# A change to a kernel

A Trainium2 kernel in raw Bass. Each change is traced through the code before it is run; then its result is given, and at the end why.

## The inputs

From the reference program:

~~~python
D_MODEL = 2048
BATCH = 1
SEQ = 512
DEPTH = 1
DEC_BATCH = 8
DEC_SEQ = 8
PAST_LEN = 2048
PAGE_SIZE = 128
D_MIX = D_MODEL
W_A = D_MIX // 2
W_B = D_MIX - W_A
HD_A = 128
H_A = W_A // HD_A
CHUNK = 128
H_B = 8
DV_B = W_B // H_B
DH_B = DV_B // 2
D_IN = 2 * W_A + 3 * W_B
D_FF = (11 * D_MODEL) // 4
CONV_W = 3
Q_BLOCK = 128
EPS = 1e-6
SPARE_NUM = 5
SPARE_DEN = 4
kernel_name = 'hymba_gmlp_diffattn_convffn_step'
_drawn_inputs = setup_inputs
def setup_inputs(seed: int = 0) -> dict:
    key = jax.random.key(seed)
    ks = jax.random.split(key, 26)
    n_pages = PAST_LEN // PAGE_SIZE
    n_phys = (DEC_BATCH * n_pages * SPARE_NUM) // SPARE_DEN
    f32 = jnp.float32
    nrm = lambda k, shape, s: jax.random.normal(k, shape, f32) * s
    gain = lambda k, n: 1.0 + 0.05 * jax.random.normal(k, (DEPTH, n), f32)
    perm = jax.random.permutation(ks[5], n_phys)[:DEC_BATCH * n_pages]
    return {
        'x_prompt': nrm(ks[0], (BATCH, SEQ, D_MODEL), 1.0),
        'x_sample': nrm(ks[1], (DEC_BATCH, DEC_SEQ, D_MODEL), 1.0),
        'cache_k': nrm(ks[2], (DEPTH, n_phys, PAGE_SIZE, H_B, DV_B), 1.0),
        'cache_v': nrm(ks[3], (DEPTH, n_phys, PAGE_SIZE, H_B, DV_B), 1.0),
        'state_conv': nrm(ks[4], (DEPTH, DEC_BATCH, CONV_W - 1, 2 * D_FF), 1.0),
        'page_table': perm.reshape(DEC_BATCH, n_pages).astype(jnp.int32),
        'g_pre_mix': gain(ks[6], D_MODEL),
        'w_in': nrm(ks[7], (DEPTH, D_MODEL, D_IN), D_MODEL ** -0.5),
        'g_v_a': 1.0 + 0.05 * jax.random.normal(ks[8], (DEPTH, H_A, HD_A), f32),
        'w_s': nrm(ks[9], (DEPTH, H_A, CHUNK, CHUNK), CHUNK ** -0.5),
        'b_s': 1.0 + 0.1 * jax.random.normal(ks[10], (DEPTH, H_A, CHUNK), f32),
        'lam_q1': nrm(ks[11], (DEPTH, DH_B), 0.1),
        'lam_k1': nrm(ks[12], (DEPTH, DH_B), 0.1),
        'lam_q2': nrm(ks[13], (DEPTH, DH_B), 0.1),
        'lam_k2': nrm(ks[14], (DEPTH, DH_B), 0.1),
        'g_subln': gain(ks[15], DV_B),
        'w_out': nrm(ks[16], (DEPTH, D_MIX, D_MODEL), D_MIX ** -0.5),
        'g_post_mix': gain(ks[17], D_MODEL),
        'g_pre_ffn': gain(ks[18], D_MODEL),
        'w_up': nrm(ks[19], (DEPTH, D_MODEL, 2 * D_FF), D_MODEL ** -0.5),
        'w_conv': nrm(ks[20], (DEPTH, CONV_W, 2 * D_FF), CONV_W ** -0.5),
        'b_conv': nrm(ks[21], (DEPTH, 2 * D_FF), 0.02),
        'w_down': nrm(ks[22], (DEPTH, D_FF, D_MODEL), D_FF ** -0.5),
        'g_post_ffn': gain(ks[23], D_MODEL),
    }
def setup_inputs(seed=0):
    import zlib
    import numpy as np
    out = dict(_drawn_inputs(seed))
    spreads = {}
    factors = {'b_conv': 3.502}
    for name, (base, spread) in spreads.items():
        noise = np.random.default_rng([zlib.crc32(name.encode()), seed]).standard_normal(out[name].shape)
        drawn = base * np.exp(spread * noise) if base else spread * noise
        out[name] = __import__('jax').numpy.asarray(drawn.astype(out[name].dtype))
    for name, factor in factors.items():
        out[name] = (out[name] * factor).astype(out[name].dtype)
    return out
~~~

## The kernel

This version passes the check below. Parts that the changes do not touch are left out, as marked.

~~~python
import numpy as np
import concourse.bass as bass
from concourse import mybir
P = 128
ALU = mybir.AluOpType
ACT = mybir.ActivationFunctionType
AX = mybir.AxisListType
F32 = mybir.dt.float32
F32R = mybir.dt.float32r
I32 = mybir.dt.int32
D = 2048
SEQ = 512
DB, DT = 8, 8
NS = DB * DT
T = SEQ + NS
TH = T // 2
KD = D // P
# ... lines 18 to 23 left out
KF = FF // P
GRP = 4
ROUNDS = KF // GRP
EPS = 1e-6
# ... lines 28 to 33 left out
U_QK, U_V, U_HEADS, U_OUT, U_FFN = 0, 8, 12, 44, 76
IN0, IN1 = 2, 11
HK = KD // 2
OPS = 7
SLOTS = 3
A11, A12, A21, A22 = range(4)
O_A11, O_S1, O_S3, O_S2, O_A12, O_A22, O_S4 = range(OPS)
B12 = OPS
OP_ORDER = (O_A11, O_S1, O_S3, O_S2, O_A12, O_A22, O_S4)
EDGE_ORDER = (O_A11, O_S1, O_A12, O_S3, O_S2, O_A22, O_S4)
FORMS = (O_A11, O_A12, B12, O_S4, O_S1, O_S3, O_S2, O_A22)
FIRST_USE = ((0, A11), (0, A12), (0, A21), (0, A22), (1, A11), (1, A21), (1, A12), (1, A22))
U_END = U_FFN + 2 * KD
U_WIDE = U_OUT + 6
DN_GROUPS = ((0, 4, None), (4, 7, None), (7, 11, 0), (7, 11, 1))
IN_UNITS = 4 * (IN1 - IN0)
UNITS = U_FFN + 2 * 2 * KF + KF * KD // 8 + IN_UNITS
# ... lines 51 to 56 stand in the diff
MIX_SEQ = (*range(H - 1), KD - 2, KD - 1, *range(H - 1, KD - 2))
FIRST_UNITS = {1: 1, 3: 2}
SSQ_COL = 256
PSLOTS = 8
C_PRE, C_POST, C_FFN, C_LAST = 0, 16, 32, 48
C_VA, C_SUB, C_B, C_W = 64, 72, 73, 73 + 2 * KF
C_MASK = C_W + 3 * 2 * KF
C_SEL = C_MASK + DT
C_ALL = C_SEL + 2
# ... lines 66 to 75 left out
def seq(n, o):
    return OPS * (n - 1) + ops_of(n).index(o)
# ... lines 78 to 83 left out
def in_seq(n, o):
    return OPS * (n - IN0) + in_order(n).index(o)
# ... lines 86 to 93 left out
class Chain:
    def __init__(self, eng, sem, base, per=0, j=0):
        self.eng, self.sem, self.base, self.per, self.j, self.c = eng, sem, base, per, j, 0
    def link(self, ins):
        self.c += 1
        ins.then_inc(self.sem, 1)
        self.eng.wait_ge(self.sem, self.base + self.c + (self.per * self.j if self.per else 0))
    def close(self, n):
        assert self.c == n, (self.c, n)
def build(nc, xT, wstream, kpages, vpages, state, ptab, consts, lams, wsT, wblk, bs,
# ... lines 104 to 111 left out
    def sb(name, shape, dt=F32, at=None):
        size = int(np.prod(shape[1:])) * 4
        size = (size + 31) // 32 * 32
        if at is None:
            off = top[0]
            top[0] += size
        else:
            off = at[0]
            at[0] += size
            at[1] = max(at[1], at[0])
        return nc.alloc_sbuf_tensor_at(name, shape, dt, offset=off)
# ... lines 123 to 128 left out
    cs = sb("cs", [P, C_ALL])
# ... lines 130 to 132 left out
    R = sb("R", [P, T])
# ... lines 134 to 140 left out
    xraw = sb("xraw", [P, KD, T], at=a)
    t_hi = nc.alloc_sbuf_tensor_at("t_hi", [P, 4, HK, TH], F32R, offset=free0)
    t_sums = nc.alloc_sbuf_tensor_at("t_sums", [P, 4, HK, TH], F32, offset=a[0])
# ... lines 144 to 148 left out
    iu3 = sb("iu3", [P, TH], at=b)
    b_at = b[0]
    qst = [sb(f"qst{t}", [P, DB, 32], at=b) for t in range(2)]
    kns = sb("kns", [P, DB, H, DT], at=b)
# ... lines 153 to 162 stand in the diff
    kT = sb("kT", [P, SEQ], at=c)
    qb = sb("qb", [P, H, 32], at=c)
    knew = sb("knew", [P, H, DT], at=c)
# ... lines 166 to 171 left out
    S = sb("S", [P, PAGES * P + DT], at=c)
# ... lines 173 to 209 left out
        return nc.alloc_sbuf_tensor_at(name, [P, UNIT], dt, offset=w_at + q * UNIT * 4)
# ... lines 211 to 229 left out
    assert d[1] <= mix_at and max(ro) + 2 * HK * TH * 4 <= mix_at
    early = nc.alloc_sbuf_tensor_at("early", [P, H - 1, T], F32, offset=free0)
    assert (H - 1) * T <= PSLOTS // 2 * H * P
    mix = nc.alloc_sbuf_tensor_at("mix", [P, KD, T], F32, offset=mix_at)
    f = [mix_at, 0]
    p1 = [nc.alloc_sbuf_tensor_at(f"p1_{i}", [P, TH], F32, offset=R_at + i * TH * 4) for i in range(2)]
# ... lines 236 to 238 left out
    assert f[0] <= mix_at + HK * T * 4
# ... lines 240 to 244 left out
    y = nc.alloc_sbuf_tensor_at("y", [P, KD, T], F32, offset=free0)
# ... lines 246 to 250 left out
    sql = sb("sql", [P, 2, T], at=t_)
    accl = sb("accl", [P, T], at=t_)
    for z in (a, b, b2, c, d, f, g, t_):
        assert z[1] <= TOP, z
    pb = nc.alloc_psum_tensor("pb", [P, 8, 512], F32)
    def sem(name):
        return nc.alloc_semaphore(name)
    w_landed = [sem(f"w_landed{i}") for i in range(RAW + 2)]
    w_hi, w_lo, w_used = sem("w_hi"), sem("w_lo"), sem("w_used")
    lam_landed = sem("lam_landed")
    c_landed, p_landed, ready = sem("c_landed"), sem("p_landed"), sem("consts_ready")
    x_landed = [sem(f"rows_landed{i}") for i in range(len(X_PARTS))]
# ... lines 263 to 268 stand in the diff
    s_stored = sem("sample_k_stored")
    z_stored = [sem(f"head_stored{t}") for t in range(2)]
    t_sum, t_hid, t_lod = (sem(x) for x in ("x_form_sum", "x_form_hi", "x_form_lo"))
    v_evac, vT_ready, vt_evac = sem("v_evac"), sem("vT_ready"), sem("vt_evac")
    v_stored = [sem("v_stored0"), sem("v_stored1")]
    pg_landed = [sem(f"pages_landed{i}") for i in range(PSLOTS // 2)]
    pg_used = sem("pages_used")
    hq_landed, sq_landed, hv_landed, sv_landed, g_landed, b_landed = (sem(x) for x in (
# ... lines 277 to 282 left out
    s = {n: sem(n) for n in names_h}
    m_landed = [sem(f"operand_landed{i}") for i in range(4)]
    m_hi, m_lo, m_acc, m_copied, m_sq = (sem(x) for x in (
        "mix_hi", "mix_lo", "out_acc", "out_copied", "out_sq"))
    h_tmp, h_done, h_sq, h_acc, h_sum = (sem(x) for x in ("h_scaled", "h_done", "h_sq", "h_acc", "h_summed"))
    h_stored = [sem(f"h_stored{i}") for i in range(4)]
    u_landed = [sem(f"unit_landed{q}") for q in range(4)]
    u_half = sem("first_half_used")
    u_hi, u_lo, u_sum, u_used = (sem(x) for x in ("unit_hi", "unit_lo", "unit_sum", "unit_used"))
    f_scaled, f_raw, f_hi, f_lo = (sem(x) for x in ("ffn_scaled", "ffn_sums", "ffn_hi", "ffn_lo"))
    st_landed, st_in, hist_cp, ub_zero = (sem(x) for x in ("state_landed", "state_in", "hist_out", "ub_zero"))
    p1_done, u2_done, u3_done, c11_done, c12_done, c21_done, c22_done = (sem(x) for x in (
        "p1_copied", "u2_done", "u3_done", "c11_done", "c12_done", "c21_done", "c22_done"))
    tap2, tap1, cv_done, gelu_done, gv_done = (sem(x) for x in (
        "tap2_done", "tap1_done", "conv_done", "gelu_done", "gv_done"))
    g_stored = [sem(f"g_stored{i}") for i in range(2)]
    hist_stored = sem("hist_stored")
    gd_landed = m_landed
    g_hi, g_lo = sem("g_hi"), sem("g_lo")
    dn_ready, dn_done = sem("down_ready"), sem("down_added")
    y_tmp, y_done, y_stored, ssq_mm = (sem(x) for x in ("y_scaled", "y_done", "y_stored", "ssq_mm"))
    v, sc, pl, te, sy = nc.vector, nc.scalar, nc.gpsimd, nc.tensor, nc.sync
    def halves(ap):
        return ap.rearrange("p (c n) -> p c n", c=2)
# ... lines 307 to 313 left out
    def w_split_hi(base, c, per=0, j=0):
        u = base + c
        sc.wait_ge(w_landed[c % RAW], 16 * ((u + 4) // RAW + 1) + (16 * (per // RAW) * j if per else 0))
        sc.wait_ge(w_used, u + 1 + (per * j if per else 0))
        sc.activation(wh[:, c % HL, :], wraw[:, c % RAW, :], ACT.Copy).then_inc(w_hi, 1)
    def w_split_lo(base, c, per=0, j=0):
        pl.wait_ge(w_hi, base + c + 5 + (per * j if per else 0))
        pl.tensor_tensor(wl[:, c % HL, :], wraw[:, c % RAW, :], wh[:, c % HL, :].bitcast(F32),
                         ALU.subtract).then_inc(w_lo, 1)
    def unit_mm(bank, base, c, hi, lo, k0, nk, first, last, col=0, per=0, j=0, k_sem=None):
        te.wait_ge(w_lo, base + c + 1 + (per * j if per else 0))
        slot = c % HL
        for kt in range(nk):
            if k_sem is not None:
                te.wait_ge(k_sem, k0 + kt + 1)
# ... lines 329 to 342 left out
    def tile_out(bank):
        return pb[:, bank:bank + 2, 0:TH]
# ... lines 345 to 359 left out
    def wait_past(eng, sem_, n):
        if type(n) is not int or n > 0:
            eng.wait_ge(sem_, n)
# ... lines 363 to 374 left out
    def head_loads(eng, q, j):
        wait_past(eng, s["pscore_ready"], 4 * j)
        q.dma_start(qT[:], zq_d[bass.ds(j, 1), :, 0:SEQ].rearrange("a p n -> (a p) n")).then_inc(hq_landed, 16)
        q.dma_start(kT[:], k_out[bass.ds(j, 1), :, 0:SEQ].rearrange("a p n -> (a p) n")).then_inc(hq_landed, 16)
        wait_past(eng, s["snew_ready"], j)
        q.dma_start(qb[:].rearrange("p h n -> p (h n)"),
                    qs_d[:, bass.ds(j, 1), :].rearrange("p a n -> p (a n)")).then_inc(sq_landed, 16)
        q.dma_start(knew[:].rearrange("p h n -> p (h n)"),
                    ks_d[:, bass.ds(j, 1), :].rearrange("p a n -> p (a n)")).then_inc(sq_landed, 16)
    def gate_loads(eng, q, j):
        wait_past(eng, s["gm_ready"], j)
        q.dma_start(ws[:], wsT[bass.ds(j, 1)].rearrange("a p n -> (a p) n")).then_inc(g_landed, 16)
        q.dma_start(wb[:], wblk[bass.ds(j, 1)].rearrange("a p n -> (a p) n")).then_inc(g_landed, 16)
# ... lines 388 to 392 left out
    def bias_load(eng, q, j):
        wait_past(eng, s["ao_sample"], j)
        q.dma_start(bsb[:], bs[bass.ds(j, 1), :].to_broadcast([P, P])).then_inc(b_landed, 16)
    block = nc.Block().__enter__()
    @block.sync
    def _(sp):
# ... lines 399 to 403 left out
        for q, (k0, k1) in enumerate(X_PARTS):
            sp.dma_start(xraw[:, k0:k1, :], xT[:, k0:k1, :]).then_inc(x_landed[q], 16)
            if q == 0:
                sp.dma_start(cs[:], consts).then_inc(c_landed, 16)
# ... lines 408 to 438 left out
        for n in range(IN0, IN1):
            if n + 1 < IN1:
                sp.wait_ge(u_lo, in_seq(n, O_S1) + 1)
# ... lines 442 to 449 left out
            if n + 1 < IN1:
                sp.wait_ge(u_sum, 4 * (n - IN0) + 4)
                in_load(n + 1, A11)
                sp.wait_ge(u_lo, in_seq(n, O_A22) + 1)
# ... lines 454 to 462 left out
        sp.wait_ge(u_lo, in_seq(IN1 - 1, O_S1) + 1)
# ... lines 464 to 478 left out
        sp.wait_ge(u_used, IN_OPS)
        for n in range(8):
            page(n, 0)
# ... lines 482 to 491 stand in the diff
                page(n, j)
            if type(j) is int and j == 0:
                sp.wait_ge(v_stored[0], 16 * H)
                sp.wait_ge(v_stored[1], 16 * H)
                token_loads(sp, sy, 0)
# ... lines 497 to 513 left out
        def raw_part(t, k0, k1, n0, n1):
            return xo[:, t, 1, k0:k1, n0:n1].bitcast(F32)
# ... lines 516 to 565 left out
        for n in range(1, KF):
# ... lines 567 to 575 left out
            if n + 1 < KF:
                sp.wait_ge(u_sum, 4 * IN_N + 4 * n)
                up_load(n + 1, A11)
                sp.wait_ge(u_lo, at(n, O_A22) + 1)
# ... lines 580 to 586 left out
        def down_load(q):
# ... lines 588 to 591 left out
            else:
                sp.wait_ge(u_lo, at(KF - 1, {A21: O_S1, A22: O_A22, A12: O_S4}[DN_RAW[q]]) + 1)
# ... lines 594 to 625 left out
        def y_store(half, k):
            sp.wait_ge(y_done, KD * half + k + 2)
            sp.dma_start(y_out[:, k:k + 2, TH * half:TH * (half + 1)], y[:, k:k + 2, TH * half:TH * (half + 1)]
# ... lines 629 to 643 left out
    def _(act):
        def first_split_hi(u):
            act.wait_ge(w_landed[u % RAW], 16 * (u // RAW + 1))
            sc.activation(wh[:, u, :], wraw[:, u % RAW, :], ACT.Copy).then_inc(w_hi, 1)
        first_split_hi(0)
# ... lines 649 to 656 stand in the diff
                sc.activation(xh[:, k, :], xraw[:, k, :], ACT.Copy, scale=cs[:, C_PRE + k:C_PRE + k + 1]
# ... lines 658 to 672 stand in the diff
            if o == O_A11:
                act.wait_ge(u_landed[A11], 16 * i + 16)
            elif o == O_A12:
                act.wait_ge(u_landed[A12], 16 * i + 16)
            elif o == O_A22:
                act.wait_ge(u_landed[A22], 16 * i + 16)
            else:
                act.wait_ge(u_sum, 4 * i + {O_S3: 1, O_S1: 2, O_S2: 3, O_S4: 4}[o])
            if q < SLOTS:
                act.wait_ge(w_used, U_QK + 6 + q)
            else:
                act.wait_ge(u_used, q - SLOTS + 1)
# ... lines 685 to 692 stand in the diff
        def in_p1(n):
            act.wait_ge(u_used, in_seq(n, O_A11) + 1)
            wait_past(act, u2_done, n - IN0)
            sc.activation(ip1[:], prod(n, O_A11), ACT.Copy).then_inc(p1_done, 1)
        def sample_cols(h):
            t = h % 2
            act.wait_ge(q_evac, h + 1)
            act.wait_ge(pool_c, 2)
            wait_past(act, z_stored[t], 48 * (h // 2))
            for z in range(2):
                o = 2 * DT * t + DT * z
                sc.activation(qst[t][DH * z:DH * z + DH, :, o:o + DT],
                              zt[t][0][DH * z:DH * z + DH, SEQ:T].rearrange("p (b n) -> p b n", b=DB),
                              ACT.Copy).then_inc(smp, 1)
# ... lines 707 to 727 stand in the diff
            for q in range(3):
                in_hi(n, o_[q])
            in_p1(n)
            in_hi(n, o_[3])
            in_hi(n, o_[4])
            if n <= H:
                sample_cols(n - 1)
            in_hi(n, o_[5])
            in_hi(n, o_[6])
        for u in range(U_V, U_V + 4):
# ... lines 738 to 742 left out
            sc.activation(wh[:, u % HL, :], wraw[:, u % RAW, :], ACT.Copy).then_inc(w_hi, 1)
        for c in range(4):
            w_split_hi(U_V, c)
        def batch(j, first=False, last=False):
            wait_past(act, s["spv_ready"], j)
            def copy_scores(g_):
                act.wait_ge(pg_used, 2 * PAGES * j + 4 * g_ + 4)
                sc.activation(S[:, SEQ * g_:SEQ * (g_ + 1)], pb[:, 2 + g_ % 2, :], ACT.Copy
                              ).then_inc(s["st_copied"], 1)
            def p_exp(g_):
# ... lines 753 to 756 left out
                sc.activation(W[:, o:o + n], pb[:, 6, 0:n], ACT.Exp, scale=SCALE, bias=pneg[:, 0:1],
                              accum_out=psm[:, 2 * g_:2 * g_ + 1]).then_inc(s["pexp_done"], 1)
                wait_past(act, s["pw_done"], 4 * j + g_)
                sc.activation(E2[:, 0:n], pb[:, 7, 0:n], ACT.Exp, scale=SCALE, bias=pneg[:, 1:2],
# ... lines 761 to 787 left out
            sc.activation(vq[:], vg[:], ACT.Square).then_inc(s["vsq_ready"], 1)
            wait_past(act, s["vaT_ready"], j)
            act.wait_ge(c_landed, 16)
            sc.activation(vaT[:], vg[:], ACT.Copy, scale=cs[:, bass.ds(C_VA + j, 1)]).then_inc(s["va_gained"], 1)
# ... lines 792 to 825 left out
        def mix_hi(t, k):
# ... lines 827 to 832 left out
            if k == KD - 1:
                act.wait_ge(s["b_done"], H)
                n = TH if t == 0 else SEQ - TH
                ins = sc.activation(xo[:, t, 0, k, 0:n], po[:, TH * t:TH * t + n], ACT.Copy)
                if t:
                    act.wait_ge(s["bs_done"], DB)
                    ins = sc.activation(xo[:, t, 0, k, n:TH], bsmp[:, H - 1, :], ACT.Copy)
            else:
                ins = sc.activation(xo[:, t, 0, k, :], mix_raw(t, k), ACT.Copy)
# ... lines 842 to 869 left out
        def fill_hi(o):
            i = FORMS.index(o)
            for c_ in range(2):
                k0, k1 = 4 * c_, 4 * c_ + 4
# ... lines 874 to 950 left out
        def conv_tap2(n, t):
# ... lines 952 to 962 left out
            sc.activation(cv[t][:, 0:NC_], ubs[n % 2][t][:, 2:UB], ACT.Identity,
                          scale=cs[:, C_W + 4 * KF + f_:C_W + 4 * KF + f_ + 1],
                          bias=cs[:, C_B + f_:C_B + f_ + 1]).then_inc(tap2, 1)
        def p1_copy(n):
# ... lines 967 to 970 left out
            sc.activation(p1[n % 2][:], prod(n, O_A11), ACT.Copy).then_inc(p1_done, 1)
# ... lines 972 to 1007 left out
        def down_hi(q):
# ... lines 1009 to 1013 left out
            sc.activation(uh[dn_slot(q)][:], ua[DN_RAW[q % 4]][:], ACT.Copy).then_inc(u_hi, 1)
        def g_split_hi(grp, k):
# ... lines 1016 to 1018 left out
            sc.activation(gh_[:, k, :], gl_[:, k, :].bitcast(F32), ACT.Copy).then_inc(g_hi, 1)
        act.wait_ge(u_used, at(KF - 1, O_S1) + 1)
        for k in range(KD):
            if k == HK:
                act.wait_ge(u_used, at(KF - 1, O_S3) + 1)
# ... lines 1024 to 1039 left out
        for k in range(KD):
            g_split_hi(2, k)
            down_hi(36 + k)
        for q in range(52, 60):
# ... lines 1044 to 1050 stand in the diff
            sc.activation(sql[:, k % 2, cols], y[:, k, cols], ACT.Square).then_inc(y_sq, 1)
        for half in range(2):
            for mm in range(KD // 2):
                for q in range(60 + 32 * half + 4 * mm, min(64 + 32 * half + 4 * mm, len(DN_ORDER))):
                    down_hi(q)
                if half and mm == 0:
                    root(0, 0, 6)
                for k in range(2 * mm, 2 * mm + 2):
                    y_square(half, k)
        root(1, 2, 7)
    @block.gpsimd
    def _(pool):
# ... lines 1063 to 1068 left out
        pl.tensor_tensor(wl[:, 0, :], wraw[:, 0, :], wh[:, 0, :].bitcast(F32), ALU.subtract).then_inc(w_lo, 1)
        pool.wait_ge(w_hi, 2)
        pl.tensor_tensor(wl[:, 1, :], wraw[:, 1, :], wh[:, 1, :].bitcast(F32), ALU.subtract).then_inc(w_lo, 1)
        for u in range(2, 4):
            pool.wait_ge(w_hi, u + 1)
            pl.tensor_tensor(wl[:, u, :], wraw[:, u % RAW, :], wh[:, u, :].bitcast(F32),
                             ALU.subtract).then_inc(w_lo, 1)
        pl.memset(qst[0][:], 0.0)
        pl.memset(qst[1][:], 0.0).then_inc(pool_c, 1)
        for c in range(4):
            w_split_lo(U_QK, c)
        pool.dma_start(ptab_sb[:], ptab).then_inc(p_landed, 16)
        for u in range(U_V, U_V + 4):
            pool.wait_ge(w_hi, u + 1)
            pl.tensor_tensor(wl[:, u % HL, :], wraw[:, u % RAW, :], wh[:, u % HL, :].bitcast(F32),
                             ALU.subtract).then_inc(w_lo, 1)
# ... lines 1085 to 1110 left out
        for u in range(U_OUT + 4, U_FFN):
            pool.wait_ge(w_hi, u + 1)
            pl.tensor_tensor(wl[:, u % HL, :], out_raw(u), wh[:, u % HL, :].bitcast(F32),
                             ALU.subtract).then_inc(w_lo, 1)
# ... lines 1115 to 1137 left out
        for q in range(len(DN_ORDER)):
# ... lines 1139 to 1144 left out
            pl.tensor_tensor(ul[dn_slot(q)][:], ua[DN_RAW[q % 4]][:], uh[dn_slot(q)][:].bitcast(F32),
                             ALU.subtract).then_inc(u_lo, 1)
    @block.vector
    def _(dve):
        dve.wait_ge(c_landed, 16)
        ch = Chain(dve, dve_c, 0)
# ... lines 1151 to 1162 stand in the diff
                dve.wait_ge(x_hi, k + 1)
# ... lines 1164 to 1179 stand in the diff
            return t_sums[:, T_FORM[o], 4 * c_:4 * c_ + 4, :]
        def t_split_lo(o):
            i = (O_S1, O_S3, O_S2, O_A22).index(o)
            for c_ in range(2):
                dve.wait_ge(t_hid, 2 * i + c_ + 1)
# ... lines 1185 to 1202 stand in the diff
        ch.link(v.tensor_tensor(lt[:, 0:1], lt[:, 3:4], lt[:, 2:3], ALU.subtract))
# ... lines 1204 to 1209 stand in the diff
        def plain_evac(n, base):
            bank_ = 4 * (n % 2)
            tile_done(dve, base, 0)
            v.tensor_tensor(halves(zt[n % 2][0][:]), tile_out(bank_), Rh, ALU.mult).then_inc(q_evac, 1)
            tile_done(dve, base, 2)
            v.tensor_tensor(halves(zt[n % 2][1][:]), tile_out(bank_ + 2), Rh, ALU.mult).then_inc(k_evac, 1)
        def in_lo(n, o):
            q = in_seq(n, o)
            dve.wait_ge(u_hi, q + 1)
            src = {O_A11: A11, O_S1: A21, O_S3: A11, O_S2: A11, O_A12: A12, O_A22: A22, O_S4: A12}[o]
            v.tensor_tensor(il[q % SLOTS][:], ia[src][:], ih[q % SLOTS][:].bitcast(F32),
                            ALU.subtract).then_inc(u_lo, 1)
        def in_s3(n):
            dve.wait_ge(u_landed[A21], 16 * (n - IN0) + 16)
            dve.wait_ge(u_lo, in_seq(n, O_A11) + 1)
            v.tensor_tensor(ia[A11][:], ia[A11][:], ia[A21][:], ALU.subtract).then_inc(u_sum, 1)
        def in_s1(n):
            dve.wait_ge(u_landed[A22], 16 * (n - IN0) + 16)
            dve.wait_ge(u_sum, 4 * (n - IN0) + 1)
            v.tensor_tensor(ia[A21][:], ia[A21][:], ia[A22][:], ALU.add).then_inc(u_sum, 1)
        def in_s2(n):
            dve.wait_ge(u_lo, in_seq(n, O_S3) + 1)
            v.tensor_tensor(ia[A11][:], ia[A22][:], ia[A11][:], ALU.subtract).then_inc(u_sum, 1)
        def in_s4(n):
            dve.wait_ge(u_sum, 4 * (n - IN0) + 3)
            dve.wait_ge(u_lo, in_seq(n, O_A12) + 1)
            v.tensor_tensor(ia[A12][:], ia[A12][:], ia[A11][:], ALU.subtract).then_inc(u_sum, 1)
# ... lines 1237 to 1245 left out
        def in_u(n):
            i = n - IN0
            dve.wait_ge(u_used, in_seq(n, O_S2) + 1)
            dve.wait_ge(p1_done, i + 1)
            v.tensor_tensor(iu2[:], ip1[:], prod(n, O_S2), ALU.add).then_inc(u2_done, 1)
            dve.wait_ge(u2_done, i + 1)
            v.tensor_tensor(iu3[:], iu2[:], prod(n, O_S3), ALU.add).then_inc(u3_done, 1)
        def in_c22(n):
            dve.wait_ge(u3_done, n - IN0 + 1)
            z_free(n)
            v.tensor_tensor(half_z(n, 1, 1), iu3[:], prod(n, O_S1), ALU.add).then_inc(c22_done, 1)
        def in_c21(n):
            dve.wait_ge(u_used, in_seq(n, O_A22) + 1)
            v.tensor_tensor(half_z(n, 1, 0), iu2[:], prod(n, O_A22), ALU.add).then_inc(c21_done, 1)
        def in_c11(n):
            dve.wait_ge(u_used, in_seq(n, O_A12) + 1)
            v.tensor_tensor(half_z(n, 0, 0), prod(n, O_A12), Rt[0], ALU.mult).then_inc(c11_done, 1)
        def in_c12(n):
            dve.wait_ge(u_used, in_seq(n, O_S4) + 1)
            v.tensor_tensor(half_z(n, 0, 1), iu2[:], prod(n, O_S4), ALU.add).then_inc(c12_done, 1)
        def in_k(n):
            dve.wait_ge(c22_done, n - IN0 + 1)
            dve.wait_ge(c21_done, n - IN0 + 1)
            v.tensor_tensor(zt[n % 2][1][:], zt[n % 2][1][:], R[:], ALU.mult).then_inc(k_evac, 1)
        def in_q(n):
            dve.wait_ge(c11_done, n - IN0 + 1)
            dve.wait_ge(c12_done, n - IN0 + 1)
            v.tensor_tensor(half_z(n, 0, 1), half_z(n, 0, 1), Rt[1], ALU.mult).then_inc(q_evac, 1)
        def vt_copy(i, banks, col):
            dve.wait_ge(vT_ready, i + 1)
            for t in range(2):
                wait_past(dve, v_stored[t], 32 * i)
                if i == 0 and t == 0:
                    dve.wait_ge(s_stored, 16)
                    for z in range(2):
                        dve.wait_ge(z_stored[z], 48 * H // 2)
# ... lines 1282 to 1291 stand in the diff
        plain_evac(1, U_QK + 4)
        in_lo(IN0, O_S3)
# ... lines 1294 to 1299 stand in the diff
        in_u(IN0)
        in_c22(IN0)
        in_lo(IN0, O_S4)
# ... lines 1303 to 1339 left out
        NCH = 31
        def batch(j):
            ch = Chain(dve, dve_c, base, NCH, j)
            def combine(g_):
# ... lines 1344 to 1349 left out
                v.scalar_tensor_tensor(out=W[:, o:o + n], in0=E2[:, 0:n], scalar=prs[:, 1:2], in1=W[:, o:o + n],
                                       op0=ALU.mult, op1=ALU.add).then_inc(s["pw_done"], 1)
# ... lines 1352 to 1365 left out
            def p_max(g_):
# ... lines 1367 to 1373 left out
                v.tensor_scalar(pneg[:], pmx[:], -SCALE, None, ALU.mult).then_inc(s["pneg_ready"], 1)
# ... lines 1375 to 1463 left out
        for t in range(2):
            for i, k in enumerate(MIX_SEQ):
                dve.wait_ge(m_hi, KD * t + i + 1)
                hk, lk = xo[:, t, 0, k, :], xo[:, t, 1, k, :]
                if k == KD - 1:
                    n = TH if t == 0 else SEQ - TH
                    ins = v.tensor_tensor(lk[:, 0:n], po[:, TH * t:TH * t + n], hk[:, 0:n].bitcast(F32), ALU.subtract)
                    if t:
                        ins = v.tensor_tensor(lk[:, n:TH], bsmp[:, H - 1, :], hk[:, n:TH].bitcast(F32), ALU.subtract)
                else:
                    raw = (early[:, k, TH * t:TH * (t + 1)] if k < H - 1 else
                           ao[:, TH * t:TH * (t + 1)] if k == KD - 2 else lk.bitcast(F32))
                    ins = v.tensor_tensor(lk, raw, hk.bitcast(F32), ALU.subtract)
# ... lines 1477 to 1511 left out
        def fill_sum(o, c_):
            k0, k1 = 4 * c_, 4 * c_ + 4
            out = raw_of[o][:, k0:k1, :]
            if o == O_S1:
                dve.wait_ge(f_scaled, 2 * KD)
                dve.wait_ge(w_used, U_END)
                ins = v.tensor_tensor(out, view(0, 1, k0, k1), view(0, 0, k0, k1), ALU.subtract)
            elif o == O_S3:
                ins = v.tensor_tensor(out, view(1, 1, k0, k1), view(0, 1, k0, k1), ALU.subtract)
            elif o == O_S2:
                dve.wait_ge(f_raw, 3 + c_)
                ins = v.tensor_tensor(out, raw_of[O_S3][:, k0:k1, :], view(0, 0, k0, k1), ALU.add)
            else:
                dve.wait_ge(f_raw, 5 + c_)
                dve.wait_ge(u_used, IN_OPS + 2)
                ins = v.tensor_tensor(out, view(1, 0, k0, k1), raw_of[O_S2][:, k0:k1, :], ALU.subtract)
            ins.then_inc(f_raw, 1)
        def fill_lo(o, c_):
            i = FORMS.index(o)
            k0, k1 = 4 * c_, 4 * c_ + 4
# ... lines 1532 to 1570 left out
        for c_ in range(2):
            fill_lo(O_A11, c_)
        out_acc(1, 13)
        for c_ in range(2):
# ... lines 1575 to 1586 left out
        for c_ in range(2):
# ... lines 1588 to 1590 left out
        for c_ in range(2):
# ... lines 1592 to 1654 left out
        def gate(n):
# ... lines 1656 to 1661 left out
            v.tensor_tensor(by_seq(gv[n % 2][:, SEQ:T]), cs_[0], cs_[1], ALU.mult).then_inc(gv_done, 1)
# ... lines 1663 to 1720 left out
        def g_split_lo(grp, k):
            dve.wait_ge(g_hi, (0, 16, 28)[grp] + k + 1)
            gh_, gl_ = (gbh, gbl) if grp == 1 else (xl, xh)
            v.tensor_tensor(gl_[:, k, :], gl_[:, k, :].bitcast(F32), gh_[:, k, :].bitcast(F32),
                            ALU.subtract).then_inc(g_lo, 1)
# ... lines 1726 to 1732 left out
        gate(KF - 1)
        def add_squares(half, k):
            cols = slice(TH * half, TH * (half + 1))
            dve.wait_ge(y_sq, KD + KD * half + k + 1)
# ... lines 1737 to 1743 stand in the diff
                dve.wait_ge(u_used, UP_OPS + dn_last(grp, m // 2) + 1)
            else:
                dve.wait_ge(dn_ready, KD // 2 * grp + m // 2 + 1)
            half = DN_GROUPS[grp][2]
            if half is None:
                ym, out = halves(y[:, m, :]), tile_out(2 * (m % 4))
            else:
                ym, out = y[:, m, TH * half:TH * (half + 1)], pb[:, 2 * (m % 4) + half, 0:TH]
            if grp == 0:
                v.tensor_copy(ym, out).then_inc(dn_done, 1)
            else:
                v.tensor_tensor(ym, ym, out, ALU.add).then_inc(dn_done, 1)
        def y_two(half, k):
            cols = slice(TH * half, TH * (half + 1))
            dve.wait_ge(r_landed[k // 4], 48)
            for q in range(k, k + 2):
                v.tensor_tensor(y[:, q, cols], y[:, q, cols], R[:, cols], ALU.mult).then_inc(y_tmp, 1)
            for q in range(k, k + 2):
                dve.wait_ge(y_tmp, KD * half + q + 1)
                v.scalar_tensor_tensor(out=y[:, q, cols], in0=y[:, q, cols], scalar=cs[:, C_LAST + q:C_LAST + q + 1],
                                       in1=hres[:, q, cols], op0=ALU.mult, op1=ALU.add).then_inc(y_done, 1)
# ... lines 1765 to 1774 left out
        for half in range(2):
            for m in range(KD):
                if m:
                    add_squares(half, m - 1)
                down_sum(2 + half, m)
                if half and m == 2:
                    recip(0, 6)
                if half and 3 <= m < 11:
# ... lines 1783 to 1787 left out
    def _(pe):
        pe.wait_ge(ready, 2)
        def sum_squares(bank, *parts):
            for p, (landed, count, tile) in enumerate(parts):
                pe.wait_ge(landed, count)
                for n in range(2):
                    m = te.matmul(pb[:, bank + n, 0:TH], ones[:], tile[:, n * TH:(n + 1) * TH],
                                  start=(p == 0), stop=(p == len(parts) - 1))
            m.then_inc(ssq_mm, 1)
# ... lines 1797 to 1803 stand in the diff
        def in_op(n, o):
            i, q = n - IN0, in_seq(n, o)
            pe.wait_ge(u_lo, q + 1)
# ... lines 1807 to 1811 left out
            elif o == O_S1:
# ... lines 1813 to 1816 left out
            elif o == O_S3:
# ... lines 1818 to 1821 left out
            elif o == O_S2:
# ... lines 1823 to 1828 left out
            elif o == O_A22:
# ... lines 1830 to 1836 left out
            for k in range(HK):
                whk, wlk = h_[:, k * P:(k + 1) * P], l_[:, k * P:(k + 1) * P]
                if o in T_FORM:
                    f_ = T_FORM[o]
                    if n == IN0 and k % 4 == 0:
                        pe.wait_ge(t_lod, 2 * (O_S1, O_S3, O_S2, O_A22).index(o) + k // 4 + 1)
                    xhk, xlk = t_hi[:, f_, k, :], t_lo[:, f_, k, :]
                else:
                    kk, half = {O_A11: (k, 0), O_A12: (HK + k, 0), O_S4: (HK + k, 1)}[o]
# ... lines 1846 to 2027 left out
        def half_sums(bank_, *parts):
            for p_, (landed, count, tile) in enumerate(parts):
                pe.wait_ge(landed, count)
                m = te.matmul(pb[:, bank_, 0:TH], ones[:], tile, start=p_ == 0, stop=p_ == len(parts) - 1)
            m.then_inc(ssq_mm, 1)
# ... lines 2033 to 2077 left out
        def h_sums(k0, k1):
            for k in range(k0, k1):
# ... lines 2080 to 2082 left out
                m.then_inc(ssq_mm if k == KD - 1 else h_sum, 1)
# ... lines 2084 to 2086 left out
        pe.wait_ge(sq_root, 3)
        h_sums(0, 4)
        pe.wait_ge(sq_root, 4)
# ... lines 2090 to 2095 left out
        pe.wait_ge(sq_root, 5)
        def up_op(n, o):
# ... lines 2098 to 2117 left out
            for k in range(HK):
                if n == 1 and k % 4 == 0:
                    pe.wait_ge(f_lo, 2 * FORMS.index(o) + k // 4 + 1)
# ... lines 2121 to 2129 left out
        def down_op(q, grp, mm, r):
            r0, r1, half = DN_GROUPS[grp]
            gh_, gl_ = (gbh, gbl) if grp == 1 else (xl, xh)
            pe.wait_ge(u_lo, UP_OPS + q + 1)
            for a in range(2):
# ... lines 2135 to 2138 left out
                for kk in range(GRP):
# ... lines 2140 to 2144 left out
                    for n in range(2) if half is None else (half,):
# ... lines 2146 to 2154 left out
        for q, (grp, mm, r) in enumerate(DN_ORDER):
            if q in (0, 4):
                for done in (c11_done, c12_done, c21_done):
                    pe.wait_ge(done, IN_N + KF - 1 + q // 4)
# ... lines 2159 to 2166 stand in the diff
def _tiles(w):
    return w.reshape(w.shape[0] // P, P, w.shape[1] // P, P).transpose(2, 0, 1, 3)
def _units(tiles):
    n = tiles.shape[0]
# ... lines 2171 to 2234 left out
~~~

## The check

Each version is built for the chip and then run in the instruction-level simulator with its race detector on. The run must end, and the outputs must be finite and agree with the reference within bounds. A version can fail by a data race, a semaphore race, a deadlock, NaN or inf, wrong values, a read of memory that it has not written, or a refusal by the build. The simulator fills memory that was never written with NaN and refuses most reads of bytes that still belong to an earlier tile. The race detector takes semaphore waits and drains, with what follows from them, as order. Queue order serves between TensorE's matmuls and transposes, except in the row-tile case below; on another engine it does not order a compute instruction's write after an earlier compute instruction's read, whatever the distance. It also counts as data races, when nothing orders them, two engines on one PSUM bank and 32-partition quadrant, reads included; two matmuls from different row tiles of one tiling mode into one bank and quadrant; and two Pool instructions in which different Q7 cores both read or both write the same 16 partitions, the cores being counted from each operand's start partition. A wait on an engine's compute instruction covers its earlier compute instructions. Most reads of SBUF or PSUM bytes last written under another tensor's name are refused, padding included.

## Change 1, to the kernel above

~~~diff
--- before.py
+++ after.py
@@ -51,6 +51,8 @@
 IN_N = IN1 - IN0
 IN_OPS = OPS * IN_N
 UP_OPS = IN_OPS + 4 + OPS * (KF - 1)
+X_ADDS = KD // 2 - 1
+T_MADE = (O_S1, O_S3, O_S2, O_A22)
 T_FORM = {O_S1: 0, O_S3: 1, O_S2: 2, O_A22: 3}
 X_PARTS = ((0, 2), (2, 4), (4, 8), (8, 12), (12, 16))
 MIX_ORDER = [*range(H - 1), *range(H, KD - 1), H - 1, KD - 1]
@@ -153,10 +155,8 @@
     lamin = sb("lamin", [P, 4, DH], at=b)
     b2 = [b_at, 0]
     vt = [sb(f"vt{i}", [P, 5, P], at=b2) for i in range(2)]
-    b3 = [a[0] + 2 * T * 4, 0]
-    sq0 = sb("sq0", [P, 2, T], at=b3)
-    acc0 = sb("acc0", [P, T], at=b3)
-    assert b3[0] <= b_at
+    sq0 = nc.alloc_sbuf_tensor_at("sq0", [P, 2, 2, T], F32, offset=a[0] - 4 * T * 4)
+    acc0 = nc.alloc_sbuf_tensor_at("acc0", [P, 2, T], F32, offset=a[0] + 2 * T * 4)
     c = [free0, 0]
     pg = sb("pg", [P, PSLOTS, H * P], at=c)
     qT = sb("qT", [P, SEQ], at=c)
@@ -263,6 +263,7 @@
     r_landed = x_landed[:4]
     x_sq, x_hi, x_lo, x_acc = sem("xy_squares"), sem("x_hi"), sem("x_lo"), sem("xy_squares_added")
     y_sq, y_acc = x_sq, x_acc
+    x_scaled = sem("x_scaled")
     sq_root, R_ready = sem("sq_root"), sem("R_ready")
     dve_c, pool_c, lam_sum, lam_exp = sem("dve_chain"), sem("pool_chain"), sem("lam_sum"), sem("lam_exp")
     q_evac, k_evac, smp = sem("q_evac"), sem("k_evac"), sem("sample_cols")
@@ -482,10 +483,10 @@
             if n % 2:
                 w_load(U_V, n // 2)
             if n == 3:
+                head_loads(sp, sy, 0)
+                gate_loads(sp, sy, 0)
+                bias_load(sp, sy, 0)
                 v_store(H // 2 - 2)
-        head_loads(sp, sy, 0)
-        gate_loads(sp, sy, 0)
-        bias_load(sp, sy, 0)
         v_store(H // 2 - 1)
         def batch_loads(j, last=False):
             for n in range(8, 12):
@@ -649,8 +650,15 @@
         act.wait_ge(c_landed, 16)
         def x_squares(k0, k1):
             for k in range(k0, k1):
-                wait_past(act, x_acc, k - 1)
-                sc.activation(sq0[:, k % 2, :], xraw[:, k, :], ACT.Square).then_inc(x_sq, 1)
+                i = k // 2
+                wait_past(act, x_acc, i - 2)
+                out = sq0[:, i % 2, k % 2, :] if i else acc0[:, k, :]
+                sc.activation(out, xraw[:, k, :], ACT.Square).then_inc(x_sq, 1)
+        def x_scale(k0, k1):
+            for k in range(k0, k1):
+                act.wait_ge(x_lo, k + 1)
+                sc.activation(xraw[:, k, :], xraw[:, k, :], ACT.Copy, scale=cs[:, C_PRE + k:C_PRE + k + 1]
+                              ).then_inc(x_scaled, 1)
         for q, (k0, k1) in enumerate(X_PARTS):
             act.wait_ge(x_landed[q], 16)
             for k in range(k0, k1):
@@ -658,15 +666,20 @@
                               ).then_inc(x_hi, 1)
             if q in FIRST_UNITS:
                 first_split_hi(FIRST_UNITS[q])
-        x_squares(0, 2)
+        x_squares(0, 4)
         first_split_hi(3)
-        x_squares(2, 12)
+        x_squares(4, 12)
         w_split_hi(U_QK, 0)
         x_squares(12, KD)
+        x_scale(0, 4)
+        w_split_hi(U_QK, 1)
+        x_scale(4, KD - 4)
+        w_split_hi(U_QK, 2)
         act.wait_ge(lam_sum, 2)
         sc.activation(lt[:, 2:4], lt[:, 0:2], ACT.Exp).then_inc(lam_exp, 1)
-        for c in range(1, 4):
-            w_split_hi(U_QK, c)
+        act.wait_ge(ssq_mm, 1)
+        sc.activation(halves(R[:]), tile_out(6), ACT.Sqrt, scale=1.0 / D, bias=EPS).then_inc(sq_root, 1)
+        x_scale(KD - 4, KD)
         def in_hi(n, o):
             q = in_seq(n, o)
             i = n - IN0
@@ -685,8 +698,8 @@
             src = {O_A11: A11, O_S1: A21, O_S3: A11, O_S2: A11, O_A12: A12, O_A22: A22, O_S4: A12}[o]
             sc.activation(ih[q % SLOTS][:], ia[src][:], ACT.Copy).then_inc(u_hi, 1)
         def t_split_hi(o):
-            act.wait_ge(t_sum, 8)
             for c_ in range(2):
+                act.wait_ge(t_sum, 2 * T_MADE.index(o) + c_ + 1)
                 k0, k1 = 4 * c_, 4 * c_ + 4
                 sc.activation(t_hi[:, T_FORM[o], k0:k1, :], t_sums[:, T_FORM[o], k0:k1, :], ACT.Copy
                               ).then_inc(t_hid, 1)
@@ -707,21 +720,20 @@
             act.wait_ge(k_evac, h + 1)
             sc.activation(kns[:, :, h, :], zt[t][1][:, SEQ:T].rearrange("p (b n) -> p b n", b=DB), ACT.Copy
                           ).then_inc(smp, 1)
-        act.wait_ge(ssq_mm, 1)
-        sc.activation(halves(R[:]), tile_out(6), ACT.Sqrt, scale=1.0 / D, bias=EPS).then_inc(sq_root, 1)
+        t_split_hi(O_S1)
+        w_split_hi(U_QK, 3)
+        t_split_hi(O_S3)
         in_hi(IN0, O_A11)
-        t_split_hi(O_S1)
+        sample_cols(0)
         in_hi(IN0, O_S1)
         in_hi(IN0, O_A12)
-        t_split_hi(O_S3)
-        sample_cols(0)
+        t_split_hi(O_S2)
+        in_hi(IN0, O_S3)
         in_p1(IN0)
-        in_hi(IN0, O_S3)
-        t_split_hi(O_S2)
+        sample_cols(1)
+        in_hi(IN0, O_S2)
         t_split_hi(O_A22)
-        in_hi(IN0, O_S2)
         in_hi(IN0, O_A22)
-        sample_cols(1)
         in_hi(IN0, O_S4)
         for n in range(IN0 + 1, IN1):
             o_ = in_order(n)
@@ -1044,7 +1056,7 @@
             down_hi(q)
         def y_square(half, k):
             act.wait_ge(dn_done, 2 * KD + KD * half + k + 1)
-            wait_past(act, y_acc, KD + (KD - 1) * half + k - 1)
+            wait_past(act, y_acc, X_ADDS + (KD - 1) * half + k - 1)
             if k < 2:
                 act.wait_ge(u_used, UP_OPS + 56)
             cols = slice(TH * half, TH * (half + 1))
@@ -1151,12 +1163,9 @@
         ch.link(v.tensor_scalar(gsub[:], cs[:, C_SUB:C_SUB + 1], 1.0 - LAM_INIT, None, ALU.mult))
         def add_x_squares(k0, k1):
             for k in range(k0, k1):
-                dve.wait_ge(x_sq, k + 1)
-                if k == 0:
-                    v.tensor_copy(acc0[:], sq0[:, 0, :]).then_inc(x_acc, 1)
-                else:
-                    dve.wait_ge(x_acc, k)
-                    v.tensor_tensor(acc0[:], acc0[:], sq0[:, k % 2, :], ALU.add).then_inc(x_acc, 1)
+                dve.wait_ge(x_sq, 2 * k + 2)
+                wait_past(dve, x_acc, k - 1)
+                v.tensor_tensor(acc0[:], acc0[:], sq0[:, k % 2, :, :], ALU.add).then_inc(x_acc, 1)
         for q, (k0, k1) in enumerate(X_PARTS):
             dve.wait_ge(x_landed[q], 16)
             for k in range(k0, k1):
@@ -1164,16 +1173,12 @@
                 v.scalar_tensor_tensor(out=xl[:, k, :], in0=xraw[:, k, :], scalar=cs[:, C_PRE + k:C_PRE + k + 1],
                                        in1=xh[:, k, :].bitcast(F32), op0=ALU.mult, op1=ALU.subtract
                                        ).then_inc(x_lo, 1)
-        add_x_squares(0, KD)
+        add_x_squares(1, KD // 2)
         dve.wait_ge(lam_landed, 16)
         for z in range(2):
             v.tensor_tensor_reduce(out=lamin[:, 2 * z, :], in0=lamin[:, 2 * z, :], in1=lamin[:, 2 * z + 1, :],
                                    scale=1.0, scalar=0.0, op0=ALU.mult, op1=ALU.add,
                                    accum_out=lt[:, z:z + 1]).then_inc(lam_sum, 1)
-        for k in range(KD):
-            dve.wait_ge(x_sq, k + 1)
-            ins = v.tensor_scalar(xraw[:, k, :], xraw[:, k, :], cs[:, C_PRE + k:C_PRE + k + 1], None, ALU.mult)
-        ch.link(ins)
         def xv(half_k, half_t, c_):
             return xraw[:, HK * half_k + 4 * c_:HK * half_k + 4 * c_ + 4, TH * half_t:TH * (half_t + 1)]
         def t_raw(o, c_):
@@ -1185,18 +1190,21 @@
                 v.tensor_tensor(t_lo[:, T_FORM[o], 4 * c_:4 * c_ + 4, :], t_raw(o, c_),
                                 t_hi[:, T_FORM[o], 4 * c_:4 * c_ + 4, :].bitcast(F32), ALU.subtract
                                 ).then_inc(t_lod, 1)
-        for c_ in range(2):
+        def t_s1(c_):
+            dve.wait_ge(x_scaled, 4 * c_ + 4)
             v.tensor_tensor(t_raw(O_S1, c_), xv(0, 1, c_), xv(0, 0, c_), ALU.subtract).then_inc(t_sum, 1)
-        for c_ in range(2):
+        def t_s3(c_):
+            dve.wait_ge(x_scaled, 4 * c_ + 12)
             v.tensor_tensor(t_raw(O_S3, c_), xv(1, 1, c_), xv(0, 1, c_), ALU.subtract).then_inc(t_sum, 1)
-        for c_ in range(2):
+        def t_s2(c_):
             dve.wait_ge(t_sum, c_ + 1)
-            v.tensor_tensor(t_raw(O_S2, c_), xv(1, 1, c_), t_raw(O_S1, c_), ALU.subtract
-                            ).then_inc(t_sum, 1)
-        for c_ in range(2):
+            v.tensor_tensor(t_raw(O_S2, c_), xv(1, 1, c_), t_raw(O_S1, c_), ALU.subtract).then_inc(t_sum, 1)
+        def t_a22(c_):
             dve.wait_ge(t_sum, 5 + c_)
-            v.tensor_tensor(t_raw(O_A22, c_), xv(1, 0, c_), t_raw(O_S2, c_), ALU.subtract
-                            ).then_inc(t_sum, 1)
+            v.tensor_tensor(t_raw(O_A22, c_), xv(1, 0, c_), t_raw(O_S2, c_), ALU.subtract).then_inc(t_sum, 1)
+        t_s1(0)
+        t_s1(1)
+        t_s3(0)
         dve.wait_ge(sq_root, 1)
         v.reciprocal(R[:], R[:]).then_inc(R_ready, 1)
         dve.wait_ge(lam_exp, 1)
@@ -1204,6 +1212,7 @@
         ch.link(v.tensor_scalar(neglam[:], lt[:, 0:1], -LAM_INIT, None, ALU.add))
         ch.link(v.tensor_scalar(sgn[:], cs[:, C_SEL + 1:C_SEL + 2], neglam[:, 0:1], None, ALU.mult))
         ch.link(v.tensor_tensor(sgn[:], sgn[:], cs[:, C_SEL:C_SEL + 1], ALU.add))
+        t_s3(1)
         dve.wait_ge(R_ready, 1)
         Rh = halves(R[:])
         Rt = [R[:, TH * t:TH * (t + 1)] for t in range(2)]
@@ -1282,10 +1291,12 @@
                 v.tensor_copy(vt[t][:, 0:4, :], pb[:, banks[t], :].rearrange("p (b n) -> p b n", b=4))
                 v.tensor_copy(vt[t][0:NS, 4, :], pb[0:NS, banks[2], t * P:t * P + P]).then_inc(vt_evac, 1)
         plain_evac(0, U_QK)
+        t_split_lo(O_S1)
         in_lo(IN0, O_A11)
         in_s3(IN0)
         in_s1(IN0)
-        t_split_lo(O_S1)
+        t_s2(0)
+        t_s2(1)
         in_lo(IN0, O_S1)
         in_lo(IN0, O_A12)
         t_split_lo(O_S3)
@@ -1294,6 +1305,8 @@
         in_s2(IN0)
         t_split_lo(O_S2)
         in_lo(IN0, O_S2)
+        t_a22(0)
+        t_a22(1)
         in_s4(IN0)
         t_split_lo(O_A22)
         in_lo(IN0, O_A22)
@@ -1737,7 +1750,7 @@
             if k == 0:
                 v.tensor_copy(accl[:, cols], sql[:, 0, cols]).then_inc(y_acc, 1)
             else:
-                dve.wait_ge(y_acc, KD + (KD - 1) * half + k)
+                dve.wait_ge(y_acc, X_ADDS + (KD - 1) * half + k)
                 v.tensor_tensor(accl[:, cols], accl[:, cols], sql[:, k % 2, cols], ALU.add).then_inc(y_acc, 1)
         def down_sum(grp, m):
             if m % 2:
@@ -1797,7 +1810,7 @@
         tile_mm(0, U_QK, 0, k_sem=x_lo)
         tile_mm(2, U_QK, 2)
         unit_mm(4, U_QK, 4, xh, xl, 0, 8, True, False).then_inc(w_used, 1)
-        sum_squares(6, (x_acc, KD, acc0))
+        sum_squares(6, (x_acc, X_ADDS, acc0[:, 0, :]), (x_acc, X_ADDS, acc0[:, 1, :]))
         unit_mm(4, U_QK, 5, xh, xl, 8, 8, False, True).then_inc(w_used, 1)
         pe.wait_ge(sq_root, 1)
         tile_mm(6, U_QK, 6)
@@ -2159,8 +2172,8 @@
                 pe.wait_ge(u2_done, IN_N + KF - 2 + q // 4)
             down_op(q, grp, mm, r)
             if q == 89:
-                half_sums(0, (y_acc, 2 * KD - 1, accl[:, 0:TH]), (y_sq, 2 * KD, sql[:, 1, 0:TH]))
-        half_sums(2, (y_acc, 3 * KD - 2, accl[:, TH:T]), (y_sq, 3 * KD, sql[:, 1, TH:T]))
+                half_sums(0, (y_acc, X_ADDS + KD - 1, accl[:, 0:TH]), (y_sq, 2 * KD, sql[:, 1, 0:TH]))
+        half_sums(2, (y_acc, X_ADDS + 2 * KD - 2, accl[:, TH:T]), (y_sq, 3 * KD, sql[:, 1, TH:T]))
     block.__exit__(None, None, None)
 _OUTS = [((P, KD, T), "y"), ((H, P, T), "k"), ((H, 4, P, P), "v"), ((NS, H, P), "vs"), ((NS, H, P), "va"),
          ((P, 2 * KF, 18), "hist")]
~~~

### Trace

1. Hunks in order.
- X_ADDS = 7 and T_MADE are new.
- sq0 becomes [P,2,2,T] at `a[0] - 4*T*4`. acc0 becomes [P,2,T] at `a[0] + 2*T*4`.
- Semaphore x_scaled is new.
- SP: head_loads, gate_loads and bias_load move into `n == 3`.
- ACT: squares go in pairs; x_scale scales xraw in place; the Sqrt moves earlier; t_split_hi waits per chunk instead of `t_sum >= 8`; the IN0 order changes.
- y_square, add_squares and half_sums replace the KD base by X_ADDS.
- DVE: pair adds; the xraw scaling is removed with one Chain link; the sums become t_s1, t_s3, t_s2, t_a22 and are spread out, t_s2 after `t_split_lo(O_S1)` and t_a22 after `t_split_lo(O_S2)`.
- PE: sum_squares takes two parts over banks 6 and 7.

2. Square slots. Pair 0 writes acc0. Pairs 1 and 2 write sq0 slots 1 and 0 with no wait. Pair 3 reuses slot 1 after `x_acc >= 1`, which is the add of pair 1. Pair 7 waits for x_acc >= 5, the add of pair 5, which used the same slot. Add k waits x_sq >= 2k+2: 4 for k=1, covering acc0 as well, and 16 for k=7. It also waits x_acc >= k-1, the previous in-place add. The chain closes with x_acc = 7.

3. Does the in-place scaling on ACT overtake ACT's own Square reads? Queue order does not help there. Pair 7's x_acc >= 5 implies add 5, which waited for x_sq >= 12, so squares 0..11 are finished before x_scale(0,12). Rows 12..15 are scaled after `act.wait_ge(ssq_mm, 1)`, which follows x_acc >= 7 and so x_sq >= 16. The xh copy and DVE's xl read are covered by `act.wait_ge(x_lo, k + 1)`. These accesses are ordered.

4. Final-stage counts. Half 0 adds take y_acc from 7 to 22 and half 1 to 37. `X_ADDS + KD - 1` = 22 and `X_ADDS + 2*KD - 2` = 37. y_square at k=2 waits for 8, which is the add of k=0. All agree.

5. PE sums. The parts are acc0[:,0,:] and acc0[:,1,:], with start on part 0 and stop on part 1 in each of banks 6 and 7. There is one ssq_mm increment, as before. The operands keep F32 and the widths are TH = 288. Legal and complete.

6. Removed Chain link. The scaling's `ch.link(ins)` is gone. Whether the chain constants (`base`, `close`) are literals or taken from ch.c is in left-out lines, so it stays undecided here.

7. Layout of the t tensors. One T row is 576*4 = 2304 bytes. xraw, t_hi and t_sums are 36,864 bytes each (4*8*288*4 = 16*2304). The old t_split_hi waited for all eight sums and the new one does not. Does t_hi at `offset=free0` share bytes with xraw? The allocation of `a` and of t_lo is left out, so the space is counted.
- xh and xl, [KD,T] each: 73,728.
- Weight units: unit_mm runs 8 tiles of 128 columns, so 4096 bytes each. wh and wl are written at indices 0..3: 32,768.
- cs: C_ALL = 73+88+264+8+2 = 435 words, about 1,740. R: 2,304.
- Sum, without wraw: 110,540.
SBUF has 229,376 bytes per partition, so at most 118,836 remain. Three 36,864 blocks plus the four zt tiles (9,216) need 119,808, before wraw, iu3 and kns. So xraw, t_hi, t_sums and t_lo fit in two blocks only.

8. Which pairs share? t_sums is computed from xraw, so those two are distinct blocks, and `at=a` followed by t_sums at `a[0]` says the same. t_hi is computed from t_sums and read with it in t_split_lo, so t_hi is not on t_sums; it lies on xraw, which fits `offset=free0`. t_lo is used beside t_hi, so t_lo lies on t_sums. The old `act.wait_ge(t_sum, 8)` is what protected xraw from t_hi. xh, xl, wh and wl stay live for in-projection operands and U_QK units in the same period, so none of them can lend a block.

9. Bytes by form. Form f covers xraw rows 4f..4f+3, and chunk c two of those rows. S1 high parts: rows 0..3. S3: rows 4..7. S2: rows 8..11. A22: rows 12..15.
- ACT: t_split_hi(O_S1) chunk 0 waits only `t_sum >= 1`, chunk 1 `t_sum >= 2`, and they write rows 0..3.
- DVE: t_s3(0) makes t_sum 3 and reads `xv(0, 1, 0)`, rows 0..3.
Is there another order? ACT's earlier waits in this stretch are x_lo, x_acc, lam_sum, ssq_mm and the weight waits. lam_sum precedes the sums on DVE, and ssq_mm follows only `ready`, x_lo, x_acc and weights. None follows t_s3(0). The read and write are unordered, so this is a data race.

10. S3 high chunk 0 waits t_sum >= 3 and writes rows 4 and 5. t_s3(1), the increment to 4, reads rows 4..7 after the sq_root work. Unordered as well.

11. Later accesses on the same blocks are wrong on every schedule. DVE's `t_split_lo(O_S1)` overwrites the S1 sums with t_lo, then t_s2(0) reads `t_raw(O_S1, 0)` under the name t_sums. `t_split_lo(O_S2)` needs t_hi's S2 parts, which cover xraw rows 8..11, and t_a22(0) then reads `xv(1, 0, 0)` from those rows. Both are reads of bytes last written under another name, but they come later than step 9.

12. sq0 and acc0. The old acc0, read by PE, could not sit inside t_sums, since the old sums had no wait on PE; so a[0] had moved past t_sums. sq0 then covers the A22 form, written by t_a22 only after sq_root, which follows x_acc >= 7. acc0 lies two rows past a[0]; which tile is there is left out. plain_evac(1) comes after sq_root, so zt[1] would be safe.

13. SP hunk. For j=0 the s[...] waits are skipped by wait_past. qT lies at free0 + 32,768, across the end of t_hi. `sp.wait_ge(u_used, IN_OPS)` precedes the loop, so the last t_hi reads are finished. The stored q and k of head 0 being complete rests on left-out waits.

14. Weighing. The pair squares, ACT scaling and renumbered counts hold. The fault is the lost `t_sum >= 8` with t_hi on xraw. The first conflict is ACT's first S1 high write against DVE's t_s3(0) read, unordered in the program itself. The refused reads of step 11 are certain but later. The forecast is a data race, with a stale-name read as the runner-up.

Verdict before the run: it fails with a data race (chance of passing: 7 in 100).

### Result

The version failed with a data race.

~~~text
RaceCondition: Single-core race (core 0)
WRITE(t_hi_64) without proper synchronization with prior op READ(xraw_63) which is DVE instruction #31, but this WRITE is only synchronized with DVE instructions through #29.
Prior Instruction I-7789 : DVE TensorTensor wait:S[x_scaled]>=12 out=[dt.float32@t_sums_65_set+2304:[[9216, 128], [1, 1152]]] in=[dt.float32@xraw_63_set+4896:[[9216, 128], [576, 4], [1, 288]], dt.float32@xraw_63_set+288:[[9216, 128], [576, 4], [1, 288]]] op=AluOpType.subtract  update:S[x_form_sum]++1
Current Instruction I-3048 : ACT Activation wait:S[x_form_sum]>=1 out=[dt.float32r@t_hi_64_set:[[9216, 128], [1, 1152]]] in=[dt.float32@t_sums_65_set:[[9216, 128], [1, 1152]], 0, 1, 0] func=ActivationFunctionType.Copy  update:S[x_form_hi]++1
~~~

## Trying a fix

Step 9: DVE #31 is t_s3(0), reading xraw+288; ACT's t_hi write waits only `x_form_sum` 1, reaching #29. Steps 10 and 11 name siblings. Repair: counts past each overwritten xraw reader, t_s2 and t_a22 before those overwrites, and a DVE wait at 6 protecting S1 sums.

~~~diff
--- before.py
+++ after.py
@@ -53,5 +53,5 @@
 UP_OPS = IN_OPS + 4 + OPS * (KF - 1)
 X_ADDS = KD // 2 - 1
-T_MADE = (O_S1, O_S3, O_S2, O_A22)
+T_MADE = {O_S1: 3, O_S3: 4, O_S2: 8, O_A22: 8}
 T_FORM = {O_S1: 0, O_S3: 1, O_S2: 2, O_A22: 3}
 X_PARTS = ((0, 2), (2, 4), (4, 8), (8, 12), (12, 16))
@@ -700,5 +700,5 @@
         def t_split_hi(o):
             for c_ in range(2):
-                act.wait_ge(t_sum, 2 * T_MADE.index(o) + c_ + 1)
+                act.wait_ge(t_sum, T_MADE[o])
                 k0, k1 = 4 * c_, 4 * c_ + 4
                 sc.activation(t_hi[:, T_FORM[o], k0:k1, :], t_sums[:, T_FORM[o], k0:k1, :], ACT.Copy
@@ -1292,10 +1292,13 @@
                 v.tensor_copy(vt[t][0:NS, 4, :], pb[0:NS, banks[2], t * P:t * P + P]).then_inc(vt_evac, 1)
         plain_evac(0, U_QK)
+        t_s2(0)
+        t_s2(1)
+        dve.wait_ge(t_sum, 6)
         t_split_lo(O_S1)
         in_lo(IN0, O_A11)
         in_s3(IN0)
         in_s1(IN0)
-        t_s2(0)
-        t_s2(1)
+        t_a22(0)
+        t_a22(1)
         in_lo(IN0, O_S1)
         in_lo(IN0, O_A12)
@@ -1306,6 +1309,4 @@
         t_split_lo(O_S2)
         in_lo(IN0, O_S2)
-        t_a22(0)
-        t_a22(1)
         in_s4(IN0)
         t_split_lo(O_A22)
~~~

Counts 3 and 4 follow the S3 sums' reads of xraw rows 0..7; count 8 follows all reads of rows 8..15 and of the S2 sums. DVE's wait at 6 keeps `t_lo` off S1 sums still being read. DVE reaches t_a22 without needing ACT's S2 split, so no waiting cycle appears. The moved head loads, the acc0 neighbours and the removed Chain link rest on left-out lines and may hide a second fault, but a pass is more likely. Chance of passing: 66 in 100.

The patched version passed the check.

The run confirms, in the check (the patched version was not run on a chip), that the patch cures the race. It gives up the finest overlap: the high splits for S2 and A22 wait for all eight sums, and `t_s2` and `t_a22` come earlier. The added DVE wait at 6 rests on a guess at left-out lines, that `t_lo` lies on `t_sums`. It may be more order than needed.

## Why change 1 failed

The deciding rule is that, between two engines, semaphore waits and drains, with what follows from them, give order, and timing does not. It comes from the stated check. The Trainium skill's architecture overview also calls unsynchronised access by two engines a real hazard. Before the change, `act.wait_ge(t_sum, 8)` held every high split behind every read of `xraw` by the sums.

A chip would be harmed (not run). Even without the race, `t_a22(0)` follows `t_split_lo(O_S2)`, whose wait on `t_hid` means that its rows already hold S2 high parts.

The trace in hindsight. Step 9 decided it. One side remark is false: step 13 puts `qT` across the end of `t_hi`, but its 2,048 bytes from free0 + 32,768 end at free0 + 34,816, inside the 36,864 bytes of `t_hi`. The wait on `u_used` named there covers it either way. The layout in steps 7 and 8 was deduced by a space count with allocations left out. The message confirms `t_hi` on `xraw`. `t_lo` on `t_sums` stays an inference that no run tested, and so does the part of step 11 about `t_s2` that rests on it.

The patched version lacks the order faulted in steps 10 and 11. Its pass settles, for the check, the chain constants of step 6, the placement of `sq0` and `acc0` in step 12 and the moved loads of step 13, since the patch leaves all of them alone.

To carry over. When one wait for all results is split into a wait per chunk, list the buffers whose bytes the new writes overlay, and check that each write is still ordered after the last reader of the overlaid rows, by its own wait or by what follows from others, and not only after the producer of the data being copied.
